# A change to a kernel

A Trainium2 kernel in raw Bass. Each change is traced through the code before it is run; then its result is given, and at the end why.

## The inputs

From the reference program:

~~~python
D_MODEL = 1024
BATCH = 1
SEQ = 256
DEPTH = 1
EPS = 1e-6
CONV_WIDTH = 4
N_BRANCHES = 3
GMLP_WIDTH = D_MODEL
GMLP_GROUPS = 8
GMLP_GROUP_DIM = GMLP_WIDTH // GMLP_GROUPS
GMLP_CHUNK = 128
LRU_WIDTH = D_MODEL
LRU_HEADS = 8
LRU_HEAD_DIM = LRU_WIDTH // LRU_HEADS
LRU_C = 8.0
SSD_WIDTH = D_MODEL
SSD_HEAD_DIM = 64
SSD_HEADS = SSD_WIDTH // SSD_HEAD_DIM
SSD_GROUPS = 4
SSD_HEADS_PER_GROUP = SSD_HEADS // SSD_GROUPS
SSD_STATE = 128
SSD_CHUNK = 128
SSD_CONV_DIM = SSD_WIDTH + 2 * SSD_GROUPS * SSD_STATE
MLP_HIDDEN = 4 * D_MODEL
GMLP_IN = 2 * GMLP_WIDTH
LRU_IN = 2 * LRU_WIDTH
SSD_IN = SSD_WIDTH + SSD_CONV_DIM + SSD_HEADS
GATE_IN = N_BRANCHES * D_MODEL
D_IN = GMLP_IN + LRU_IN + SSD_IN + GATE_IN
SPLIT_POINTS = (GMLP_IN,
                GMLP_IN + LRU_IN,
                GMLP_IN + LRU_IN + SSD_WIDTH,
                GMLP_IN + LRU_IN + SSD_WIDTH + SSD_CONV_DIM,
                GMLP_IN + LRU_IN + SSD_IN)
HEAD_DIM = 64
ATT_HEADS = 8
D_FF = 2816
def setup_inputs(seed=0):
    out = dict(first_inputs(seed))
    for name, value in second_inputs(seed + 1).items():
        if name != "x":
            out[name + "_2"] = value
    return out
def setup_inputs(seed=0):
    import zlib
    import numpy as np
    out = dict(_drawn_inputs(seed))
    spreads = {}
    factors = {'lru_b_r': 8.0,
     'lru_b_i': 6.653,
     'rwkv_w2_2': 2.798,
     'rwkv_k_k_2': 2.768,
     'rwkv_lnx_w_2': 3.679,
     'rwkv_lnx_b_2': 22.2,
     'ffn2_post_g_2': 3.543,
     'attn_out_g_2': 2.824,
     'rwkv_r_k_2': 2.892}
    for name, (base, spread) in spreads.items():
        noise = np.random.default_rng([zlib.crc32(name.encode()), seed]).standard_normal(out[name].shape)
        drawn = base * np.exp(spread * noise) if base else spread * noise
        out[name] = __import__('jax').numpy.asarray(drawn.astype(out[name].dtype))
    for name, factor in factors.items():
        out[name] = (out[name] * factor).astype(out[name].dtype)
    return out
~~~

## The kernel

This version passes the check below. Parts that the changes do not touch are left out, as marked.

~~~python
from contextlib import ExitStack
import numpy as np
import concourse.bass as bass
from concourse import mybir
F32 = mybir.dt.float32
F32R = mybir.dt.float32r
BF16 = mybir.dt.bfloat16
ALU = mybir.AluOpType
ACT = mybir.ActivationFunctionType
AX_X = mybir.AxisListType.X
P = 128
T = 256
D = 1024
KB = D // P
# ... lines 15 to 17 left out
TILE = KB * P
EPS = 1e-6
GN_EPS = 64e-5
SSD_HEADS = 16
# ... lines 22 to 54 left out
def plan():
    segments, start = [], 0
    def seg(name, dram, first, n, operand, kt=KB):
# ... lines 58 to 64 left out
    seg("xb", "w_in", 16, 8, "hn")
# ... lines 66 to 101 left out
def tiles(eng, n, peel=False, unroll=False):
    if unroll:
# ... lines 104 to 117 left out
        yield i, i % RING, i // RING
def at(eng, i, size=1):
    return bass.ds(i * size, size)
class Steps:
    def __init__(self, eng, sem):
        self.eng, self.sem, self.n = eng, sem, 0
    def do(self, ins):
        ins.then_inc(self.sem, 1)
        self.n += 1
    def settle(self, back=0):
        self.eng.wait_ge(self.sem, self.n - back)
SMALL_EVENTS = (
    "x_in consts_in late_in lru_w_in step_v step_a sq rms_mm rms_sqrt hi_ready lo_ready tiles_used evacuated "
    "act_out op_ready zeroed ssd_silu conv_done rs_col_mm dt_mm rs_ready sp_z sp_exp sp_ln sp_u adt acs_mm acs "
    "ds_exp xs_tr xs_ev b_tr b_ev cb_mm cbm xdec st_mm st_ev rb_mm e_min e_exp ex_exp mt ce y_mm y_ev "
    "yz gn_sq gn_mm gn_sqrt gn_done "
    "v_sum_mm v_cent v_sq v_var_mm v_sqrt v_scaled v_norm v_tr v_ev gws mix_mm mix_ev "
    "merged lru_conv ri_mm ri_sig lru_at lru_q lru_sqrt lru_done ssd_done "
    "hid_t hid_w "
    "x_final "
    "rope_in att_in rwkv_in masks_in shifted lora_in w_mm w_sig a_mm a_sig g_mm g_ev kk_sq kk_mm kk_sqrt "
    "lw_scan l_ex ex_exp2 n_exp p_exp bonus_in bonus_mm rope_mm rope_ev "
    "vt_tr vt_ev s_mm s_ev s_red s_exp p_tr p_ev o_mm o_sq o_sqrt o_fin o_tr "
    "v_tok_mm v_tok_ev kka cb_made cbaq_made y_att_ev prod_mm la_ev nt_ev qb_ev ac_ev qc_ev nt_in ct_ev bt_ev tc_first "
    "ttc_first u_mm u_ev t_mm t_ev tt_mm tt_ev bonus_ev y_taken "
    "x_mm x_ev sa_mm sa_ev yy_mm ss_mm ss_ev y_sq y_sqrt y_norm y_fm out_done"
).split()
def allocate(nc, ctx):
    k = Kit()
    k.nc = nc
    def sb(name, shape, dtype=F32):
        return ctx.enter_context(nc.sbuf_tensor(name, shape, dtype))
    k.raw = sb("raw_ring", [P, RING, TILE])
    k.whi = sb("weight_hi", [P, RING, TILE], F32R)
    k.wlo = sb("weight_lo", [P, RING, TILE], F32R)
    k.x = sb("x_stream", [P, KB, T])
    k.cols = sb("cols", [P, NCOLS])
    k.ones = sb("ones", [P, P])
    k.ident = sb("ident", [P, P])
    k.tri = sb("tri", [P, P])
    k.blk = sb("block_ones", [P, P])
    k.rs = sb("rs", [P, T])
    k.sd = sb("sd", [P, T])
    k.eps = sb("eps", [P, 2])
    k.rv = sb("rv", [P, T])
    k.wdt = sb("dt_weight", [P, KB, 16])
    k.wdt_hi = sb("dt_weight_hi", [P, KB, 16], F32R)
    k.wdt_lo = sb("dt_weight_lo", [P, KB, 16], F32R)
    k.pre = sb("pre", [P, RING, T])
    k.small = sb("small", [P, 640])
    arena_floats = 22592
    arena_at = -(-nc.sbuf_base // 32) * 32
    k.arena = sb("arena", [P, arena_floats + 6 * KB * T])
    k.operand = {}
    for n, name in enumerate(("A", "B0", "B1")):
        off = arena_at + 4 * (arena_floats + 2 * n * KB * T)
        k.operand[name] = [
            nc.alloc_sbuf_tensor_at(f"operand_{name}_{part}", [P, KB, T], F32R, offset=off + 4 * h * KB * T)
# ... lines 176 to 182 stand in the diff
    k.s = {name: ctx.enter_context(nc.semaphore(name)) for name in SMALL_EVENTS}
    k.segs = {g.name: g for g in plan()}
    k.total = sum(g.n for g in k.segs.values())
    k.made, n = {}, 0
    for name, blocks, buf in OPERANDS:
        k.made[name] = Operand(n, blocks, k.operand[buf])
        n += blocks
    last_use = {}
    for name, _, buf in OPERANDS:
        k.made[name].free = last_use.get(buf, 0)
        last_use[buf] = max([g.start + g.n for g in k.segs.values() if g.operand == name], default=0)
    k.act_before, k.act_after, n = {}, {}, 0
    for name, blocks in ACT_SEGMENTS:
        k.act_before[name], n = n, n + blocks
        k.act_after[name] = n
    def region(start, blocks, width=T):
        return k.arena[:, start:start + blocks * width].rearrange("p (b t) -> p b t", b=blocks)
    pad = T + 3
# ... lines 201 to 207 stand in the diff
    k.v = region(10288, 8)
    k.u = region(12336, 8)
    k.xb_pad = region(2048, 8, pad)
    k.gt = region(14384, 8)
    k.g = region(16432, 8)
    k.mt = region(16432, 2)
    k.ex = region(16432 + 512, 2, P)
    k.ce = region(16432 + 768, 2, P)
    k.gn_sq = k.gt
    k.vt = region(4144, NCH, D)
    k.m = region(18480, 8)
    k.cbm = region(18480, NCH * GROUPS, P)
    k.bt = k.arena[:, 18480 + 1024:18480 + 1536]
    k.e = region(18480 + 1536, 2)
    k.gn_rs = k.arena[:, 18480:18480 + 512]
    k.gmix = k.arena[:, 18480 + 512:18480 + 1024]
    k.gn_sd = region(18480 + 1024, 2, 512)
    k.wr = region(20528, 8, P)
    k.wi = region(21552, 8, P)
    k.gws = region(20528, 8, P)
    k.bs = region(21552, 8, P)
    k.xb = k.v
    k.r = region(4144, 8)
    k.i = region(4144 + 2048, 8)
    k.a = region(0, 8)
    k.t = region(2048, 8)
    k.sq0 = k.v
    k.sq = k.g
    k.f = k.z
    k.hid = k.v
    k.sg = k.u
    k.stack = sb("stacked_identity", [P, RC])
    k.us = region(0, 15)
    k.upad = region(3840, 15, T + 2)
    k.qkv = region(7712, 12)
    k.gout = region(3072, 4)
    k.lw = region(4096, 8)
    k.kk = region(6144, 4)
    k.reset = k.arena[:, 20000:21024]
    k.bv = region(1024, 4)
    k.y_att = region(10784, 4)
    k.ia = region(11808, 8)
    k.lc = region(13856, 8)
    k.lx = region(15904, 8)
    k.en = region(17952, 8)
    k.kd = region(20000, 8)
    tail = arena_floats
    k.cbaq = k.arena[:, tail + 4096:tail + 12288].rearrange("p (w d b t) -> p w d b t", w=4, d=2, b=AB)
    k.att_v = region(tail, NCH, 512)
    k.att_s = region(tail + 1024, 2, 512)
    k.att_p = region(tail + 2048, 2, 512)
    k.att_o = region(tail + 3072, NCH, 512)
    k.att_mask = region(22048, 2)
    units = lambda start: region(start, 8, RC)
    k.vtok = k.arena[:, 4096:5120].rearrange("p (c b v) -> p c b v", b=AB, c=NRC)
    k.masks = k.arena[:, 5120:6144]
    k.levels = k.masks.rearrange("p (d m t) -> p d m t", d=2, m=8)
    k.nt, k.tc, k.uc = ([units(7680 + 1536 * lane + 512 * n) for lane in range(2)] for n in range(3))
# ... lines 266 to 268 left out
    k.ysq = k.arena[:, 2560:3072].rearrange("p (c b v) -> p c b v", b=AB, c=2)
# ... lines 270 to 272 left out
    k.lora = k.arena[:, tail + 10240:tail + 11776].rearrange("p (w n) -> p w n", w=3)
# ... lines 274 to 292 left out
        self.acs = s[:, 416:448]
# ... lines 294 to 300 left out
def sync_program(k, sp, a, out):
    for seg in k.segs.values():
# ... lines 303 to 314 left out
def gpsimd_program(k, pool):
# ... lines 316 to 321 left out
    before_rwkv = k.segs["out_2"].start + RING - 1
# ... lines 323 to 330 left out
def dense(k, pe, name, peel=False, unroll=False, after=None):
    seg = k.segs[name]
    op = k.made[seg.operand]
    mm = k.nc.tensor.matmul
    for i, j, _ in tiles(pe, seg.n, peel or seg.start == 0, unroll):
        slot = (seg.start + j) % RING
        pe.wait_ge(k.s["lo_ready"], i + (seg.start + 1))
        if seg.start or not isinstance(i, int) or i >= RING:
            pe.wait_ge(k.s["evacuated"], i + (seg.start - RING + 1))
        w_hi, w_lo, ps = k.whi[:, slot, :], k.wlo[:, slot, :], k.slots[slot][:, 0:T]
        for b in range(seg.kt):
            if j == 0:
                pe.wait_ge(k.s["op_ready"], op.base + b + 1)
            n = slice(b * P, (b + 1) * P)
            mm(ps, w_hi[:, n], op.hi[:, b, :], start=b == 0, stop=False)
            mm(ps, w_hi[:, n], op.lo[:, b, :], start=False, stop=False)
            last = mm(ps, w_lo[:, n], op.hi[:, b, :], start=False, stop=b == seg.kt - 1)
        last.then_inc(k.s["tiles_used"], 1)
        if after and isinstance(i, int):
            after(i)
def column_sums(k, src, blocks, bank, weights=None):
    for b in range(blocks):
        last = k.nc.tensor.matmul(bank, (weights or k.ones)[:], src[:, b, :], start=b == 0, stop=b == blocks - 1)
    return last
def tensor_program(k, pe):
    s, mm, c = k.s, k.nc.tensor.matmul, Small(k)
    pe.wait_ge(s["consts_in"], 16 * CONST_DMAS)
    norms = [0]
    def rms_sum(norm, b, src):
        pe.wait_ge(s["sq"], KB * norm + b + 1)
        last = mm(k.bank[0][:, 0:T], k.ones[:], src[:, b, :], start=b == 0, stop=b == KB - 1)
        if b == KB - 1:
            last.then_inc(s["rms_mm"], 1)
    def sums_behind_first(name, src):
        norm = norms[0]
        norms[0] += 1
        def after(i):
            if i == 0:
                for b in range(KB):
                    rms_sum(norm, b, src)
        dense(k, pe, name, peel=True, after=after)
    def sums_of_outputs(name):
        norm = norms[0]
        norms[0] += 1
        dense(k, pe, name, unroll=True, after=lambda i: rms_sum(norm, i - 2, k.sq) if i >= 2 else None)
        for b in (KB - 2, KB - 1):
            rms_sum(norm, b, k.sq)
    sums_behind_first("xbc", k.sq0)
    dense(k, pe, "z")
    for ch in range(NCH):
        last = mm(k.bank[1][:, ch:ch + 1], k.rs[:, ch * P:(ch + 1) * P], k.ident[:, 0:1], start=True, stop=True)
    last.then_inc(s["rs_col_mm"], 1)
    op = k.made["hn"]
    for ch in range(NCH):
        tok = slice(ch * P, (ch + 1) * P)
        for b in range(KB):
            ps = k.bank[2][:, ch * 16:ch * 16 + 16]
            mm(ps, op.hi[:, b, tok], k.wdt_hi[:, b, :], start=b == 0, stop=False)
            mm(ps, op.lo[:, b, tok], k.wdt_hi[:, b, :], start=False, stop=False)
            last = mm(ps, op.hi[:, b, tok], k.wdt_lo[:, b, :], start=False, stop=b == KB - 1)
    last.then_inc(s["dt_mm"], 1)
    dense(k, pe, "v")
    dense(k, pe, "u")
    pe.wait_ge(s["adt"], 1)
    mm(k.bank[1][:, 0:32], k.tri[:], c.adt, start=True, stop=True)
    mm(k.bank[1][:, 32:64], k.ones[:], c.adt, start=True, stop=True).then_inc(s["acs_mm"], 1)
    pe.wait_ge(s["ssd_silu"], 4)
    for n in range(4):
        ch, half = n // 2, n % 2
        if n >= 2:
            pe.wait_ge(s["xs_ev"], n - 1)
        for b in range(4):
            last = k.nc.tensor.transpose(k.bank[2 + n % 2][:, b * P:(b + 1) * P],
                                         k.xc[:, half * 4 + b, ch * P:(ch + 1) * P], k.ident[:])
        last.then_inc(s["xs_tr"], 1)
    pe.wait_ge(s["xs_ev"], 3)
    for g in range(GROUPS):
        last = k.nc.tensor.transpose(k.bank[2][:, g * P:(g + 1) * P], k.xc[:, 8 + g, 0:P], k.ident[:])
    last.then_inc(s["b_tr"], 1)
    for ch in range(NCH):
        if ch == 0:
            pe.wait_ge(s["xs_ev"], 4)
        else:
            pe.wait_ge(s["b_ev"], 1)
        for g in range(GROUPS):
            tok = slice(ch * P, (ch + 1) * P)
            last = mm(k.bank[3 - ch][:, g * P:(g + 1) * P], k.xc[:, 8 + g, tok], k.xc[:, 12 + g, tok],
                      start=True, stop=True)
        last.then_inc(s["cb_mm"], 1)
    pe.wait_ge(s["xdec"], 1)
    pe.wait_ge(s["acs"], 1)
    for half in range(2):
        if half == 1:
            pe.wait_ge(s["cbm"], 2)
        for g in range(2):
            gg = half * 2 + g
            last = mm(k.bank[(1, 2)[half]][:, g * 256:(g + 1) * 256], k.bt[:, gg * P:(gg + 1) * P],
                      k.xdec[:, gg * 256:(gg + 1) * 256], start=True, stop=True)
# ... lines 429 to 446 stand in the diff
        y = k.bank[2 + b % 2]
        if h % 2 == 0 and b >= 2:
            pe.wait_ge(s["y_ev"], b - 1)
        pe.wait_ge(s["ce"], h + 1)
        mm(y[q:q + 64, 0:P], k.xdt[:, 0, h * 64:h * 64 + 64], k.mt[:, h % 2, 0:P], start=True, stop=True)
# ... lines 452 to 458 stand in the diff
    pe.wait_ge(s["act_out"], k.act_after["v"])
    pe.wait_ge(s["y_ev"], 8)
    column_sums(k, k.v, KB, k.bank[2][:, 0:T]).then_inc(s["v_sum_mm"], 1)
    dense(k, pe, "gt")
    pe.wait_ge(s["v_sq"], 2)
    column_sums(k, k.gm_sq, KB, k.bank[3][:, 0:T]).then_inc(s["v_var_mm"], 1)
    dense(k, pe, "gate_c")
    pe.wait_ge(s["gn_done"], 2)
    pe.wait_ge(s["v_norm"], KB)
    for n in range(4):
        ch, half = n // 2, n % 2
        if n >= 2:
            pe.wait_ge(s["v_ev"], n - 1)
        for b in range(4):
            last = k.nc.tensor.transpose(k.bank[n % 2][:, b * P:(b + 1) * P],
                                         k.v[:, half * 4 + b, ch * P:(ch + 1) * P], k.ident[:])
        last.then_inc(s["v_tr"], 1)
    pe.wait_ge(s["gws"], 1)
    pe.wait_ge(s["v_ev"], 4)
    for n in range(4):
        if n >= 2:
            pe.wait_ge(s["mix_ev"], n - 1)
        for g in (2 * n, 2 * n + 1):
            for ch in range(NCH):
                last = mm(k.bank[n % 2][:, (g % 2) * T + ch * P:(g % 2) * T + (ch + 1) * P],
                          k.vt[:, ch, g * P:(g + 1) * P], k.gws[:, g, :], start=True, stop=True)
        last.then_inc(s["mix_mm"], 1)
    dense(k, pe, "branch_c")
    pe.wait_ge(s["lru_w_in"], 32)
    pe.wait_ge(s["lru_conv"], 2)
    for b in range(KB):
        if b >= 2:
            pe.wait_ge(s["ri_sig"], 2 * (b - 1))
        mm(k.bank[2 + b % 2][:, 0:T], k.wr[:, b, :], k.xb[:, b, :], start=True, stop=True)
        mm(k.bank[2 + b % 2][:, T:512], k.wi[:, b, :], k.xb[:, b, :], start=True, stop=True).then_inc(s["ri_mm"], 1)
    dense(k, pe, "gate_a")
    dense(k, pe, "branch_a")
    dense(k, pe, "gate_b")
    dense(k, pe, "branch_b")
    sums_of_outputs("out")
    for c1 in range(UP_CHUNKS):
        dense(k, pe, f"mlp_up{c1}")
        if c1:
            dense(k, pe, f"mlp_down{c1 - 1}")
    sums_of_outputs(f"mlp_down{UP_CHUNKS - 1}")
    def ffn(kind):
        sums_behind_first(f"{kind}_up0", k.sq)
        for c1 in range(1, len(FF2_CHUNKS)):
            dense(k, pe, f"{kind}_up{c1}")
            dense(k, pe, f"{kind}_down{c1 - 1}")
        sums_of_outputs(f"{kind}_down{len(FF2_CHUNKS) - 1}")
    ffn("ffn1")
    sums_behind_first("rwkv_in", k.sq)
    def lora(which, src, banks, half=None):
        rows = slice(0, P) if half is None else slice(64 * half, 64 * half + 64)
        for b in range(AB):
            last = mm(banks[b // 2][:, (b % 2) * T:(b % 2 + 1) * T], k.lora[rows, which, b * P:(b + 1) * P],
# ... lines 516 to 522 left out
    dense(k, pe, "qkv")
# ... lines 524 to 527 left out
    pe.wait_ge(s["evacuated"], k.segs["qkv"].start + 12)
    for b in range(8):
        last = mm(k.slots[b // 2][:, (b % 2) * T:(b % 2 + 1) * T], k.pre[:, 2, 0:P], k.qkv[:, b, :],
# ... lines 531 to 536 left out
    s4 = k.slots
    def by_head(out, lhs, rhs, start=True, stop=True):
        for rows in (slice(0, HD), slice(HD, P)):
            last = mm(out[rows], lhs[rows], rhs[rows], start=start, stop=stop)
        return last
    pe.wait_ge(s["rope_ev"], 4)
    for ch in range(NCH):
        for b in range(AB):
            last = k.nc.tensor.transpose(k.slots[ch][:, b * P:(b + 1) * P],
                                         k.qkv[:, 8 + b, ch * P:(ch + 1) * P], k.ident[:])
        last.then_inc(s["vt_tr"], 1)
    def scores(h):
# ... lines 549 to 551 left out
        for it in range(NCH):
            last = mm(k.slots[2 + h % 2][:, it * T:(it + 1) * T], k.qkv[q:q + 64, h // 2, it * P:(it + 1) * P],
# ... lines 554 to 558 left out
    for h in range(ATT_HEADS + 1):
# ... lines 560 to 570 left out
        if h:
            g = h - 1
            pe.wait_ge(s["p_ev"], g + 1)
            for it in range(NCH):
                for jt in range(NCH):
                    last = mm(k.bank[it][:, g * 64:g * 64 + 64],
# ... lines 577 to 579 left out
        if h == 1:
            pe.wait_ge(s["kk_sq"], 1)
            for b in range(AB):
                last = mm(k.slots[b // 2][:, (b % 2) * T:(b % 2 + 1) * T], k.blk[:], k.en[:, b, :],
# ... lines 584 to 593 left out
        if h == 5:
            pe.wait_ge(s["v_tok_ev"], 2)
            pe.wait_ge(s["bonus_in"], 1)
            for b in range(AB):
                last = mm(s4[b // 2][:, (b % 2) * T:(b % 2 + 1) * T], k.blk[:], k.bonus[:, b, :],
# ... lines 599 to 602 left out
    for b in range(AB):
        for ch in range(NCH):
            last = k.nc.tensor.transpose(k.slots[b // 2][:, (b % 2) * T + ch * P:(b % 2) * T + (ch + 1) * P],
# ... lines 606 to 619 left out
    def heads(bank, u, lhs, rhs, start=True, stop=True, shared=False):
        for rows in (slice(0, HD), slice(HD, P)):
            last = mm(bank[rows, u * RC:(u + 1) * RC], lhs[rows], rhs[rows], start=start, stop=stop,
# ... lines 623 to 653 left out
        bank = k.lane[j % 2][1]
# ... lines 655 to 752 left out
def vector_evacuate(k, v, name, write, first=0, last=None):
    seg = k.segs[name]
    last = seg.n if last is None else last
    for i, j, q in tiles(v, last - first):
        slot = (seg.start + first + j) % RING
        v.wait_ge(k.s["tiles_used"], i + (seg.start + first + 1))
        write(i + first, i + (seg.start + first), j, q, k.slots[slot][:, 0:T])
def vector_to_scalar(k, v, name, first=0, last=None):
    base = k.act_before[name]
    def write(i, t, j, q, product):
        if base or not isinstance(i, int) or i >= RING:
            v.wait_ge(k.s["act_out"], i + (base - RING + 1))
        k.nc.vector.tensor_tensor(k.pre[:, (base + first + j) % RING, :], product, k.rs[:],
                                  ALU.mult).then_inc(k.s["evacuated"], 1)
    vector_evacuate(k, v, name, write, first, last)
# ... lines 768 to 800 left out
def gated_sum(k, v, gate, first=False):
    def write(i, t, j, q, product):
# ... lines 803 to 805 left out
        k.nc.vector.tensor_tensor(m if first else g, product, g, ALU.mult).then_inc(k.s["evacuated"], 1)
        if not first:
            v.wait_ge(k.s["evacuated"], t + 1)
            k.nc.vector.tensor_tensor(m, m, g, ALU.add).then_inc(k.s["merged"], 1)
    return write
def vector_program(k, v):
    s, c, nv = k.s, Small(k), k.nc.vector
# ... lines 813 to 820 left out
    make_operand(k, v, st, "hn", 0, [k.x[:, b, :] for b in range(KB)], lambda b: col(k, "norm_mix_g", b))
# ... lines 822 to 831 left out
    def padded(dst):
        def write(i, t, j, q, product):
            o = dst[:, at(v, i), 3:3 + T].rearrange("p o t -> p (o t)")
            k.nc.vector.tensor_tensor(o, product, k.rs[:], ALU.mult).then_inc(s["evacuated"], 1)
        return write
    vector_evacuate(k, v, "xbc", padded(k.xbc_pad))
    v.wait_ge(s["evacuated"], 16)
# ... lines 839 to 854 left out
    for ch in range(NCH):
        st.do(nv.scalar_tensor_tensor(c.z[:, ch * 16:ch * 16 + 16], k.bank[2][:, ch * 16:ch * 16 + 16],
                                      c.rs_col[:, ch:ch + 1], c.dtb, ALU.mult, ALU.add))
    nv.tensor_scalar(c.z[:, 32:40], k.cols[:, COLS["lru_lambda"]:COLS["lru_lambda"] + 8], -1.0, None,
                     ALU.mult).then_inc(s["sp_z"], 1)
    v.wait_ge(s["sp_z"], 1)
    st.settle()
    v.sem_inc(s["sp_z"], 1)
    vector_to_scalar(k, v, "u", 0, 4)
    v.wait_ge(s["sp_exp"], 1)
    st.do(nv.tensor_scalar(c.u, c.e, 1.0, None, ALU.add))
    st.settle()
    v.sem_inc(s["sp_u"], 1)
    st.do(nv.tensor_scalar(c.um, c.u, 1.0, None, ALU.subtract))
    st.do(nv.reciprocal(c.ru, c.u))
    st.settle(1)
    st.do(nv.tensor_tensor(c.d, c.e, c.um, ALU.subtract))
    st.settle()
    st.do(nv.tensor_tensor(c.d, c.d, c.ru, ALU.mult))
    v.wait_ge(s["sp_ln"], 1)
    st.settle()
    st.do(nv.tensor_tensor(c.ln, c.ln, c.d, ALU.add))
    st.settle()
    st.do(nv.scalar_tensor_tensor(c.sp, c.z, 0.0, c.ln, ALU.max, ALU.add))
    st.settle()
    for ch in range(NCH):
        st.do(nv.scalar_tensor_tensor(c.adt[:, ch * 16:ch * 16 + 16], c.sp[:, ch * 16:ch * 16 + 16], -1.0,
                                      c.ea, ALU.mult, ALU.mult))
    st.do(nv.tensor_scalar(c.nsp8, c.sp[:, 32:40], -8.0, None, ALU.mult))
    st.do(nv.tensor_scalar(c.psp8, c.sp[:, 32:40], 8.0, None, ALU.mult))
    st.settle()
    v.sem_inc(s["adt"], 1)
    vector_to_scalar(k, v, "u", 4, 8)
    v.wait_ge(s["acs_mm"], 1)
    st.do(nv.tensor_copy(c.acs, k.bank[1][:, 0:32]))
    st.settle()
    st.do(nv.tensor_tensor(c.dz, k.bank[1][:, 32:48], c.acs[:, 0:16], ALU.subtract))
    st.settle()
    v.sem_inc(s["acs"], 1)
    for n in range(4):
        ch, half = n // 2, n % 2
        v.wait_ge(s["xs_tr"], n + 1)
        dt = c.sp[:, ch * 16 + half * 8:ch * 16 + half * 8 + 8].unsqueeze(2).to_broadcast([P, 8, 64])
        nv.tensor_tensor(k.xdt[:, ch, half * 512:half * 512 + 512].rearrange("p (h q) -> p h q", h=8),
                         k.bank[2 + n % 2][:].rearrange("p (h q) -> p h q", h=8), dt,
                         ALU.mult).then_inc(s["xs_ev"], 1)
    v.wait_ge(s["xs_ev"], 2)
    v.wait_ge(s["ds_exp"], 1)
    nv.tensor_tensor(k.xdec.rearrange("p (h q) -> p h q", h=16), k.xdt[:, 0, :].rearrange("p (h q) -> p h q", h=16),
                     c.ds.unsqueeze(2).to_broadcast([P, 16, 64]), ALU.mult).then_inc(s["xdec"], 1)
    for ch in range(NCH):
        v.wait_ge(s["cb_mm"], ch + 1)
        nv.tensor_tensor(k.cbm[:, ch * 4:ch * 4 + 4, :], k.bank[3 - ch][:].rearrange("p (g t) -> p g t", g=4),
                         k.tri[:].unsqueeze(1).to_broadcast([P, 4, P]), ALU.mult).then_inc(s["cbm"], 1)
    v.wait_ge(s["cbm"], 2)
    cbm = k.cbm.rearrange("p (c g) t -> p c g t", c=NCH)
    def least(h):
        v.wait_ge(s["rb_mm"], h + 1)
# ... lines 913 to 919 stand in the diff
        v.wait_ge(s["y_mm"], 2 * b + 2)
        nv.scalar_tensor_tensor(k.xc[:, b, :], k.xc[:, b, :], col(k, "ssd_d", b), k.bank[2 + b % 2][:, 0:T],
                                ALU.mult, ALU.add).then_inc(s["y_ev"], 1)
# ... lines 923 to 928 stand in the diff
        g = h // 4
        v.wait_ge(s["e_exp"], h + 1)
        if h >= 2:
            v.wait_ge(s["y_mm"], h - 1)
        nv.tensor_tensor(k.mt[:, h % 2, :].rearrange("p (c t) -> p c t", c=NCH),
                         k.e[:, h % 2, :].rearrange("p (c t) -> p c t", c=NCH), cbm[:, :, g, :],
                         ALU.mult).then_inc(s["mt"], 1)
        v.wait_ge(s["ex_exp"], h + 1)
        v.wait_ge(s["mt"], h + 1)
# ... lines 938 to 946 stand in the diff
        st.settle()
        for b in range(4 * half, 4 * half + 4):
            g = (b // 2) % 2
            st.do(nv.scalar_tensor_tensor(k.z[:, b, :], k.z[:, b, :], col(k, "ssd_norm_g", b),
                                          k.gn_rs[:, g * T:(g + 1) * T], ALU.mult, ALU.mult))
        st.settle()
        v.sem_inc(s["gn_done"], 1)
        make_operand(k, v, st, "y_c", 4 * half, [k.z[:, b, :] for b in range(4 * half, 4 * half + 4)])
    v.wait_ge(s["v_sum_mm"], 1)
    st.do(nv.tensor_scalar(k.rv[:], k.bank[2][:, 0:T], 1.0 / D, None, ALU.mult))
    st.settle()
    for half in range(2):
        h4 = slice(4 * half, 4 * half + 4)
        nv.tensor_tensor(k.v[:, h4, :], k.v[:, h4, :], k.rv[:].unsqueeze(1).to_broadcast([P, 4, T]),
                         ALU.subtract).then_inc(s["v_cent"], 1)
    group_norm(0)
    vector_to_scalar(k, v, "gt", 0, 4)
    group_norm(1)
    vector_to_scalar(k, v, "gt", 4, 8)
    vector_rms(k, v, st, "v_sqrt", 1, k.rv)
    for b in range(KB):
        nv.scalar_tensor_tensor(k.v[:, b, :], k.v[:, b, :], col(k, "gmlp_ln_g", b), k.rv[:], ALU.mult,
                                ALU.mult).then_inc(s["v_scaled"], 1)
    vector_to_scalar(k, v, "gate_c")
    v.wait_ge(s["late_in"], 64)
    nv.tensor_tensor(k.gws, k.gws, k.tri[:].unsqueeze(1).to_broadcast([P, 8, P]), ALU.mult).then_inc(s["gws"], 1)
    for n in range(4):
        v.wait_ge(s["mix_mm"], n + 1)
        two = slice(2 * n, 2 * n + 2)
        nv.tensor_tensor(k.gmix[:].rearrange("p (g c t) -> p g c t", g=2, c=NCH),
                         k.bank[n % 2][:].rearrange("p (g c t) -> p g c t", g=2, c=NCH),
                         k.bs[:, two, :].unsqueeze(2).to_broadcast([P, 2, NCH, P]), ALU.add).then_inc(s["mix_ev"], 1)
        v.wait_ge(s["mix_ev"], n + 1)
        st.do(nv.tensor_tensor(k.u[:, two, :], k.u[:, two, :], k.gmix[:].rearrange("p (g t) -> p g t", g=2), ALU.mult))
        st.settle()
        make_operand(k, v, st, "y_a", 2 * n, [k.u[:, b, :] for b in (2 * n, 2 * n + 1)])
    v.wait_ge(s["v_ev"], 4)
    for half in range(2):
        conv(k, v, st, k.xb_pad, k.xb, range(4 * half, 4 * half + 4), "lru_conv_w", "lru_conv_b", 8)
        st.settle()
        v.sem_inc(s["lru_conv"], 1)
        vector_evacuate(k, v, "branch_c", gated_sum(k, v, "gate_c", first=True), 4 * half, 4 * half + 4)
    def lru(half):
        h4 = slice(4 * half, 4 * half + 4)
        v.wait_ge(s["lru_at"], 2 * half + 2)
        st.do(nv.tensor_tensor(k.i[:, h4, :], k.i[:, h4, :], k.xb[:, h4, :], ALU.mult))
        st.do(nv.tensor_tensor(k.r[:, h4, :], k.a[:, h4, :], k.a[:, h4, :], ALU.mult))
        st.settle()
        nv.scalar_tensor_tensor(k.t[:, h4, :], k.r[:, h4, :], 1.0, k.t[:, h4, :], ALU.add,
                                ALU.mult).then_inc(s["lru_q"], 1)
        v.wait_ge(s["lru_sqrt"], half + 1)
        st.do(nv.tensor_tensor(k.i[:, h4, :], k.i[:, h4, :], k.t[:, h4, :], ALU.mult))
        st.settle()
        for b in range(4 * half, 4 * half + 4):
            st.do(nv.tensor_tensor_scan(k.r[:, b, :], k.a[:, b, :], k.i[:, b, :], 0.0, ALU.mult, ALU.add))
        st.settle()
        st.do(nv.tensor_tensor(k.gt[:, h4, :], k.gt[:, h4, :], k.r[:, h4, :], ALU.mult))
        st.settle()
# ... lines 1005 to 1007 left out
    vector_evacuate(k, v, "branch_a", gated_sum(k, v, "gate_a"))
    lru(1)
    vector_to_scalar(k, v, "gate_b")
    for half in range(2):
        vector_evacuate(k, v, "branch_b", gated_sum(k, v, "gate_b"), 4 * half, 4 * half + 4)
        v.wait_ge(s["merged"], 4 * half + 4 + 8)
        make_operand(k, v, st, "merged", 4 * half, [k.m[:, b, :] for b in range(4 * half, 4 * half + 4)])
    def add_to(dst, first=False):
        def write(i, t, j, q, product):
# ... lines 1017 to 1021 left out
            ins.then_inc(s["evacuated"], 1)
        return write
    def accumulate(name, dst, first=False):
        if not first:
            v.wait_ge(s["evacuated"], k.segs[name].start)
        vector_evacuate(k, v, name, add_to(dst, first))
        v.wait_ge(s["evacuated"], k.segs[name].start + 8)
    op = k.made["hn_mlp"]
    v.wait_ge(s["tiles_used"], op.free)
    seg = k.segs["out"]
    for b, _, _ in tiles(v, seg.n, unroll=True):
        v.wait_ge(s["tiles_used"], seg.start + b + 1)
        x, hi, gain = k.x[:, b, :], op.hi[:, b, :], col(k, "norm_mlp_g", b)
        nv.tensor_tensor(x, k.slots[(seg.start + b) % RING][:, 0:T], x, ALU.add).then_inc(s["evacuated"], 1)
        v.wait_ge(s["evacuated"], seg.start + b + 1)
# ... lines 1037 to 1049 left out
    def mlp_up(chunk):
        op, base = k.made[f"mlp_hid{chunk}"], hid_done[0]
        v.wait_ge(s["tiles_used"], op.free)
        def write(i, t, j, q, product):
            nv.tensor_tensor(k.pre[:, j, :], product, k.rs[:], ALU.mult).then_inc(s["evacuated"], 1)
            v.wait_ge(s["evacuated"], t + 1)
# ... lines 1056 to 1058 left out
        vector_evacuate(k, v, f"mlp_up{chunk}", write)
# ... lines 1060 to 1067 left out
    def renew(src, gain, factor, operand=None, operand_gain=None):
        rms()
        base = renewed[0]
        if operand:
            op = k.made[operand]
            v.wait_ge(s["tiles_used"], op.free)
            renewed[0] += KB
        issued = lambda b: 0 <= b < KB
        for b in range(KB + 3):
# ... lines 1077 to 1103 left out
    def ffn_up(kind, chunk):
# ... lines 1105 to 1107 left out
        def write(i, t, j, q, product):
            e = q * 2 + j // 2
            if j % 2 == 0:
                if not isinstance(i, int) or i >= RING:
                    v.wait_ge(s["act_out"], e + (act - 1))
                nv.tensor_tensor(k.pre[:, j, :], product, k.rs[:], ALU.mult).then_inc(s["evacuated"], 1)
                return
            nv.tensor_tensor(k.pre[:, j, :], product, k.rs[:], ALU.mult).then_inc(s["evacuated"], 1)
            v.wait_ge(s["evacuated"], t + 1)
# ... lines 1117 to 1119 left out
        vector_evacuate(k, v, f"{kind}_up{chunk}", write)
# ... lines 1121 to 1140 left out
    def plain(dst, offset=0):
        def write(i, t, j, q, product):
            o = dst[:, at(v, i), offset:offset + T].rearrange("p o t -> p (o t)")
            nv.tensor_tensor(o, product, k.rs[:], ALU.mult).then_inc(s["evacuated"], 1)
        return write
    vector_evacuate(k, v, "rwkv_in", plain(k.upad, 1))
    v.wait_ge(s["evacuated"], k.segs["rwkv_in"].start + 15)
# ... lines 1148 to 1158 left out
    vector_evacuate(k, v, "qkv", plain(k.qkv), 0, 4)
    shift((4, 5, 6, 7))
    vector_evacuate(k, v, "qkv", plain(k.qkv), 4, 8)
    shift((0, 1, 2, 3))
    vector_evacuate(k, v, "qkv", plain(k.qkv), 8, 12)
# ... lines 1164 to 1215 left out
    def bonus_values():
        v.wait_ge(s["bonus_mm"], 1)
        for n in range(2):
            nv.tensor_tensor(k.bv[:, 2 * n:2 * n + 2, :], k.slots[n][:].rearrange("p (b t) -> p b t", b=2),
# ... lines 1220 to 1242 left out
    for n in range(4):
# ... lines 1244 to 1246 left out
        st.do(nv.tensor_tensor(o, k.slots[n][:].rearrange("p (b t) -> p b t", b=2), bc(k.pre[:, 1, :], 2), ALU.mult))
# ... lines 1248 to 1250 left out
    def attention_probabilities(h):
# ... lines 1252 to 1255 left out
        nv.scalar_tensor_tensor(sc, k.slots[2 + h % 2][:], HD ** -0.5, wide(k.att_mask), ALU.mult,
# ... lines 1257 to 1312 left out
    def masked(dst, bank, mask, turned=False):
# ... lines 1314 to 1396 left out
    for b in range(AB):
        last = nv.tensor_scalar(k.y_att[:, b, :], k.slots[b // 2][:, (b % 2) * T:(b % 2 + 1) * T],
# ... lines 1399 to 1437 left out
    for b in range(AB):
        st.do(nv.tensor_scalar(k.yf[:, b, :], k.slots[b // 2][:, (b % 2) * T:(b % 2 + 1) * T],
# ... lines 1440 to 1452 left out
def scalar_segment(k, act, name, work=None, first=0, last=None, every=1, unroll=False):
    seg = k.segs[name]
    last = seg.n if last is None else last
    ahead = RING - 1
    n = last - first
    if seg.start + last + ahead > k.total:
        counted = [(i, i % RING, i // RING) for i in range(n)]
    else:
        counted = tiles(act, n, seg.start + first == 0, unroll)
    for i, j, q in counted:
        t0 = seg.start + first + ahead
        if not isinstance(i, int) or t0 + i < k.total:
            slot = (t0 + j) % RING
            act.wait_ge(k.landed[slot], q * 16 + 16 * ((t0 + j) // RING + 1))
            if seg.start + first or not isinstance(i, int) or i >= 1:
                act.wait_ge(k.s["tiles_used"], i + (t0 - RING + 1))
            k.nc.scalar.activation(k.whi[:, slot, :], k.raw[:, slot, :], ACT.Copy).then_inc(k.s["hi_ready"], 1)
        if work is not None and j % every == 0:
            act.wait_ge(k.s["evacuated"], i + (seg.start + first + 1))
            work(i + first, j, q)
# ... lines 1473 to 1480 left out
            c = COLS[bias[0]] + bias[1]
            ins = k.nc.scalar.activation(o, src, func, bias=k.cols[:, bass.ds(i + c, 1)])
        ins.then_inc(k.s["act_out"], 1)
    return work
def scalar_program(k, act, a):
    s, c, na = k.s, Small(k), k.nc.scalar
    st = Steps(act, s["step_a"])
    f = na.activation
    act.dma_start(k.x[:], a["x"]).then_inc(s["x_in"], 16)
    for dst, name in ((k.cols[:], "cols"), (k.ones[:], "ones"), (k.ident[:], "ident"), (k.tri[:], "tri"),
                      (k.wdt[:], "w_dt"), (Small(k).dtb_alog, "dt_rows")):
        act.dma_start(dst, a[name]).then_inc(s["consts_in"], 16)
    for t in range(RING - 1):
        act.wait_ge(k.landed[t], 16)
        f(k.whi[:, t, :], k.raw[:, t, :], ACT.Copy).then_inc(s["hi_ready"], 1)
    act.wait_ge(s["x_in"], 16)
    norms = [0]
    def root():
        norms[0] += 1
        act.wait_ge(s["rms_mm"], norms[0])
        f(k.sd[:], k.bank[0][:, 0:T], ACT.Sqrt, bias=k.eps[:, 0:1], scale=1.0 / D).then_inc(s["rms_sqrt"], 1)
    def square(sq, src, b):
        f(sq[:, b, :], src[:, b, :], ACT.Square).then_inc(s["sq"], 1)
    act.wait_ge(s["consts_in"], 16 * CONST_DMAS)
    f(c.ea, c.alog, ACT.Exp)
    act.wait_ge(s["zeroed"], 1)
    for b in range(KB):
        square(k.sq0, k.x, b)
    root()
    for dst, name in ((k.gws, "gmlp_w"), (k.bs, "gmlp_b"), (k.blk[:], "blk"), (k.stack[:], "stack")):
        act.dma_start(dst, a[name]).then_inc(s["late_in"], 16)
    scalar_segment(k, act, "xbc")
    def silu(n):
        act.wait_ge(s["conv_done"], n + 1)
        h4 = slice(4 * n, 4 * n + 4)
        f(k.xc[:, h4, :], k.xc[:, h4, :], ACT.Silu).then_inc(s["ssd_silu"], 1)
    for half in range(2):
        silu(half)
        scalar_segment(k, act, "z", scalar_function(k, act, "z", ACT.Silu, k.z), 4 * half, 4 * half + 4)
    for half in range(2):
        silu(2 + half)
        scalar_segment(k, act, "v", scalar_function(k, act, "v", ACT.Gelu_apprx_tanh, k.v), 4 * half, 4 * half + 4)
    act.wait_ge(s["sp_z"], 2)
    st.do(f(c.ab, c.z, ACT.Abs))
    st.settle()
    f(c.e, c.ab, ACT.Exp, scale=-1.0).then_inc(s["sp_exp"], 1)
    scalar_segment(k, act, "u", scalar_function(k, act, "u", ACT.Gelu_apprx_tanh, k.u), 0, 4)
    act.wait_ge(s["sp_u"], 1)
    f(c.ln, c.u, ACT.Ln).then_inc(s["sp_ln"], 1)
    scalar_segment(k, act, "u", scalar_function(k, act, "u", ACT.Gelu_apprx_tanh, k.u), 4, 8)
    act.wait_ge(s["acs"], 1)
    f(c.ds, c.dz, ACT.Exp).then_inc(s["ds_exp"], 1)
    act.wait_ge(s["b_tr"], 1)
    f(k.bt, k.bank[2][:], ACT.Copy).then_inc(s["b_ev"], 1)
    for half in range(2):
        act.wait_ge(s["st_mm"], half + 1)
        f(k.state[:, half * 512:half * 512 + 512], k.bank[(1, 2)[half]][:], ACT.Copy).then_inc(s["st_ev"], 1)
    for h in range(SSD_HEADS):
# ... lines 1539 to 1550 stand in the diff
    for half in range(2):
        h4 = slice(4 * half, 4 * half + 4)
        act.wait_ge(s["v_cent"], half + 1)
        f(k.gm_sq[:, h4, :], k.v[:, h4, :], ACT.Square).then_inc(s["v_sq"], 1)
    scalar_segment(k, act, "gt", scalar_function(k, act, "gt", ACT.Gelu_apprx_tanh, k.gt))
    act.wait_ge(s["v_var_mm"], 1)
    f(k.sd[:], k.bank[3][:, 0:T], ACT.Sqrt, bias=k.eps[:, 0:1], scale=1.0 / D).then_inc(s["v_sqrt"], 1)
    for b in range(KB):
        act.wait_ge(s["v_scaled"], b + 1)
        f(k.v[:, b, :], k.v[:, b, :], ACT.Identity, bias=col(k, "gmlp_ln_b", b)).then_inc(s["v_norm"], 1)
    scalar_segment(k, act, "gate_c", scalar_function(k, act, "gate_c", ACT.Sigmoid, k.g, ("b_gate", 16)))
    for n in range(4):
        act.wait_ge(s["v_tr"], n + 1)
        ch, half = n // 2, n % 2
        f(k.vt[:, ch, half * 512:half * 512 + 512], k.bank[n % 2][:], ACT.Copy).then_inc(s["v_ev"], 1)
    act.wait_ge(s["mix_mm"], 4)
    act.wait_ge(s["mix_ev"], 4)
    act.dma_start(k.wr, a["lru_w_r"]).then_inc(s["lru_w_in"], 16)
    act.dma_start(k.wi, a["lru_w_i"]).then_inc(s["lru_w_in"], 16)
    scalar_segment(k, act, "branch_c")
    for b in range(KB):
        act.wait_ge(s["ri_mm"], b + 1)
        f(k.r[:, b, :], k.bank[2 + b % 2][:, 0:T], ACT.Sigmoid, bias=col(k, "lru_b_r", b)).then_inc(s["ri_sig"], 1)
        f(k.i[:, b, :], k.bank[2 + b % 2][:, T:512], ACT.Sigmoid, bias=col(k, "lru_b_i", b)).then_inc(s["ri_sig"], 1)
    act.wait_ge(s["ri_sig"], 16)
    for half in range(2):
        for b in range(4 * half, 4 * half + 4):
            na_a = f(k.a[:, b, :], k.r[:, b, :], ACT.Exp, scale=c.nsp8[:, b:b + 1])
            na_t = f(k.t[:, b, :], k.r[:, b, :], ACT.Tanh, scale=c.psp8[:, b:b + 1])
        na_a.then_inc(s["lru_at"], 1)
        na_t.then_inc(s["lru_at"], 1)
        scalar_segment(k, act, "gate_a", scalar_function(k, act, "gate_a", ACT.Sigmoid, k.g, ("b_gate", 0)),
                       4 * half, 4 * half + 4)
    def lru_root(half):
        h4 = slice(4 * half, 4 * half + 4)
        act.wait_ge(s["lru_q"], half + 1)
        f(k.t[:, h4, :], k.t[:, h4, :], ACT.Sqrt).then_inc(s["lru_sqrt"], 1)
    lru_root(0)
    scalar_segment(k, act, "branch_a")
    lru_root(1)
    scalar_segment(k, act, "gate_b", scalar_function(k, act, "gate_b", ACT.Sigmoid, k.g, ("b_gate", 8)))
    scalar_segment(k, act, "branch_b")
    finals = [0]
    def squares_of_outputs(name, src):
        scalar_segment(k, act, name, lambda i, j, q: square(k.sq, src, i), unroll=True)
        root()
    squares_of_outputs("out", k.x)
    def norm_of_stream():
        for b in range(KB):
            finals[0] += 1
            act.wait_ge(s["x_final"], finals[0])
            square(k.sq, k.x, b)
        root()
    for chunk in range(UP_CHUNKS):
        scalar_segment(k, act, f"mlp_up{chunk}")
        if chunk:
            scalar_segment(k, act, f"mlp_down{chunk - 1}")
    squares_of_outputs(f"mlp_down{UP_CHUNKS - 1}", k.x)
# ... lines 1609 to 1618 left out
    act.wait_ge(s["tiles_used"], k.segs["ffn1_down2"].start + 8)
# ... lines 1620 to 1641 left out
        last = f(k.gout[:, 2 * n:2 * n + 2, :], k.bank[n][:].rearrange("p (b t) -> p b t", b=2), ACT.Copy)
    last.then_inc(s["g_ev"], 1)
    for ch in range(NCH):
        act.wait_ge(s["vt_tr"], ch + 1)
        f(k.att_v[:, ch, :], k.slots[ch][:], ACT.Copy).then_inc(s["vt_ev"], 1)
    sm = k.small
    for h in range(ATT_HEADS):
        act.wait_ge(s["s_red"], h + 1)
        for it in range(NCH):
            x = k.att_s[:, h % 2, it * T:(it + 1) * T]
            last = f(x, x, ACT.Exp, bias=sm[:, 80 + 2 * h + it:81 + 2 * h + it],
                     accum_out=sm[:, 96 + 2 * h + it:97 + 2 * h + it])
        last.then_inc(s["s_exp"], 1)
        if h == 2:
            act.wait_ge(s["kk_mm"], 1)
            for n in range(2):
                last = f(k.en[:, 4 + 2 * n:6 + 2 * n, :], k.slots[n][:].rearrange("p (b t) -> p b t", b=2), ACT.Sqrt)
# ... lines 1659 to 1662 left out
        if h == 5:
            act.wait_ge(s["v_tok_mm"], 1)
            for n in range(2):
                f(k.vtok[:, 2 * n:2 * n + 2].rearrange("p c b v -> p (c b v)"), k.slots[n][:],
                  ACT.Copy).then_inc(s["v_tok_ev"], 1)
    act.wait_ge(s["l_ex"], 1)
    f(k.en, k.lc, ACT.Exp, scale=-1.0).then_inc(s["n_exp"], 1)
    f(k.lx, k.lx, ACT.Exp).then_inc(s["ex_exp2"], 1)
    act.wait_ge(s["n_exp"], 1)
    f(k.lc, k.lc, ACT.Exp).then_inc(s["p_exp"], 1)
# ... lines 1673 to 1732 left out
        before = (s < r) if d == 0 else (s > r)
# ... lines 1734 to 1776 left out
def layouts(i):
    w = i["w_in"][0]
    o_z, o_xbc, o_dt = 4096, 5120, 7168
    h = {
        "x": i["x"][0].T.reshape(KB, P, T).transpose(1, 0, 2),
        "w_in": np.concatenate([weight_tiles(w[:, :o_dt]), weight_tiles(w[:, o_dt + 16:])]),
        "w_dt": w[:, o_dt:o_dt + 16].reshape(KB, P, 16).transpose(1, 0, 2),
# ... lines 1784 to 1813 left out
def kernel(**inputs):
# ... lines 1815 to 1819 left out
    out = nc.dram_tensor("out_x", (P, KB, T), F32, kind="ExternalOutput").ap()
# ... lines 1821 to 1823 left out
    return np.ascontiguousarray(y.transpose(1, 0, 2).reshape(D, T).T)[None]
~~~

## The check

Each version is built for the chip and then run in the instruction-level simulator with its race detector on. The run must end, and the outputs must be finite and agree with the reference within bounds. A version can fail by a data race, a semaphore race, a deadlock, NaN or inf, wrong values, a read of memory that it has not written, or a refusal by the build. The simulator fills memory that was never written with NaN and refuses most reads of bytes that still belong to an earlier tile. The race detector takes semaphore waits and drains, with what follows from them, as order. Queue order serves between TensorE's matmuls and transposes, except in the row-tile case below; on another engine it does not order a compute instruction's write after an earlier compute instruction's read, whatever the distance. It also counts as data races, when nothing orders them, two engines on one PSUM bank and 32-partition quadrant, reads included; two matmuls from different row tiles of one tiling mode into one bank and quadrant; and two Pool instructions in which different Q7 cores both read or both write the same 16 partitions, the cores being counted from each operand's start partition. A wait on an engine's compute instruction covers its earlier compute instructions. Most reads of SBUF or PSUM bytes last written under another tensor's name are refused, padding included.

## Change 1, to the kernel above

~~~diff
--- before.py
+++ after.py
@@ -176,7 +176,7 @@
             for h, part in enumerate(("hi", "lo"))]
     k.slots = [ctx.enter_context(nc.psum_tensor(f"product{i}", [P, 512], F32)) for i in range(RING)]
     k.bank = [ctx.enter_context(nc.psum_tensor(f"bank{i}", [P, 512], F32)) for i in range(4)]
-    k.decay_bank = k.bank[0:2] + k.slots[0:2]
+    k.decay_bank = k.bank[0:2]
     k.lane = [k.bank[0:3], k.slots[0:3]]
     k.chain_bank, k.y_bank = k.bank[3], k.slots[3]
     k.landed = [ctx.enter_context(nc.semaphore(f"landed{i}")) for i in range(RING)]
@@ -201,7 +201,7 @@
     k.xbc_pad = region(0, 16, pad)
     k.xdt = region(0, NCH, D)
     k.xdec = k.arena[:, 2048:3072]
-    k.state = k.arena[:, 3072:4096]
+    k.state = k.arena[:, arena_floats + 2 * KB * T:arena_floats + 2 * KB * T + D]
     k.gm_sq = region(0, 8)
     k.xc = region(4144, 16)
     k.z = region(8240, 8)
@@ -429,18 +429,15 @@
         last.then_inc(s["st_mm"], 1)
     pe.wait_ge(s["st_ev"], 2)
     def rb(h):
-        if h >= 4:
-            pe.wait_ge(s["e_min"], h - 3)
-            pe.wait_ge(s["ex_exp"], h - 3)
+        if h >= 2:
+            pe.wait_ge(s["e_min"], h - 1)
+            pe.wait_ge(s["ex_exp"], h - 1)
         for ch in range(NCH):
-            last = mm(k.decay_bank[h % 4][:, ch * P:(ch + 1) * P],
+            last = mm(k.decay_bank[h % 2][:, ch * P:(ch + 1) * P],
                       c.adt[:, ch * 16 + h:ch * 16 + h + 1].to_broadcast([P, P]), k.tri[:],
                       start=True, stop=True)
         last.then_inc(s["rb_mm"], 1)
-    pe.wait_ge(s["evacuated"], k.segs["u"].start + 8)
-    rb(0)
-    rb(1)
-    for h in range(SSD_HEADS):
+    def head(h):
         if h + 2 < SSD_HEADS:
             rb(h + 2)
         b, q = h // 2, 64 * (h % 2)
@@ -452,7 +449,12 @@
         mm(y[q:q + 64, P:T], k.xdt[:, 1, h * 64:h * 64 + 64], k.mt[:, h % 2, P:T], start=True, stop=False)
         mm(y[q:q + 64, P:T], k.state[:, h * 64:h * 64 + 64], k.ce[:, h % 2, :], start=False,
            stop=True).then_inc(s["y_mm"], 1)
-    dense(k, pe, "xb")
+    def two_heads(i):
+        head(2 * i)
+        head(2 * i + 1)
+    rb(0)
+    rb(1)
+    dense(k, pe, "xb", unroll=True, after=two_heads)
     for g in range(GROUPS):
         pe.wait_ge(s["gn_sq"], g + 1)
         column_sums(k, k.gn_sq[:, 2 * g:2 * g + 2, :], 2, k.bank[g // 2][:, (g % 2) * T:(g % 2 + 1) * T]).then_inc(s["gn_mm"], 1)
@@ -913,7 +915,7 @@
         if h >= 2:
             v.wait_ge(s["e_exp"], h - 1)
         for ch in range(NCH):
-            last = nv.tensor_scalar(k.e[:, h % 2, ch * P:(ch + 1) * P], k.decay_bank[h % 4][:, ch * P:(ch + 1) * P],
+            last = nv.tensor_scalar(k.e[:, h % 2, ch * P:(ch + 1) * P], k.decay_bank[h % 2][:, ch * P:(ch + 1) * P],
                                     c.acs[:, ch * 16 + h:ch * 16 + h + 1], 0.0, ALU.subtract, ALU.min)
         last.then_inc(s["e_min"], 1)
     def y_out(b):
@@ -923,6 +925,7 @@
         v.wait_ge(s["y_ev"], b + 1)
         nv.tensor_tensor(k.z[:, b, :], k.z[:, b, :], k.xc[:, b, :], ALU.mult).then_inc(s["yz"], 1)
     least(0)
+    nv.memset(k.xb_pad[:, :, 0:3], 0.0)
     for h in range(SSD_HEADS):
         if h + 1 < SSD_HEADS:
             least(h + 1)
@@ -938,9 +941,9 @@
         nv.tensor_tensor(k.ce[:, h % 2, :], k.xc[:, 12 + g, P:T], k.ex[:, h % 2, :], ALU.mult).then_inc(s["ce"], 1)
         if h % 2 == 1 and h >= 3:
             y_out(h // 2 - 1)
+        if h % 2 == 1:
+            vector_evacuate(k, v, "xb", padded(k.xb_pad), h // 2, h // 2 + 1)
     y_out(7)
-    nv.memset(k.xb_pad[:, :, 0:3], 0.0)
-    vector_evacuate(k, v, "xb", padded(k.xb_pad))
     def group_norm(half):
         v.wait_ge(s["gn_sqrt"], half + 1)
         st.do(nv.reciprocal(k.gn_rs[:], k.gn_sd[:, half, :]))
@@ -1539,12 +1542,13 @@
         act.wait_ge(s["e_min"], h + 1)
         if h >= 2:
             act.wait_ge(s["ce"], h - 1)
-        f(k.ex[:, h % 2, :], k.decay_bank[h % 4][:, P:T], ACT.Exp).then_inc(s["ex_exp"], 1)
+        f(k.ex[:, h % 2, :], k.decay_bank[h % 2][:, P:T], ACT.Exp).then_inc(s["ex_exp"], 1)
         f(k.e[:, h % 2, :], k.e[:, h % 2, :], ACT.Exp).then_inc(s["e_exp"], 1)
+        if h % 2 == 1:
+            scalar_segment(k, act, "xb", None, h // 2, h // 2 + 1)
     for g in range(GROUPS):
         act.wait_ge(s["yz"], 2 * g + 2)
         f(k.gn_sq[:, 2 * g:2 * g + 2, :], k.z[:, 2 * g:2 * g + 2, :], ACT.Square).then_inc(s["gn_sq"], 1)
-    scalar_segment(k, act, "xb")
     for half in range(2):
         act.wait_ge(s["gn_mm"], 2 * half + 2)
         f(k.gn_sd[:, half, :], k.bank[half][:], ACT.Sqrt, bias=k.eps[:, 0:1], scale=1.0 / 256).then_inc(s["gn_sqrt"], 1)
~~~

### Trace

1. The diff, in order.
   - `decay_bank` shrinks from `bank[0:2] + slots[0:2]` to `bank[0:2]`.
   - `k.state` moves from arena floats 3072:4096 to `arena_floats + 2*KB*T`, 1024 wide.
   - `rb(h)` waits at `h >= 2` for `e_min` and `ex_exp` of `h - 1`, index `h % 2`. The wait on `evacuated` for u is removed, and the head body becomes `head(h)`.
   - `dense("xb")` is unrolled, with `two_heads` after each tile.
   - `least` indexes `h % 2`. The `xb_pad` memset moves behind `least(0)`, and one xb tile is evacuated per odd head.
   - ScalarE reads `decay_bank[h % 2]` and runs one xb tile of `scalar_segment` per odd head. The old whole segment goes.

2. Geometry. Four `bank` tensors and the `slots` fill PSUM; `decay_bank[h % 4]` over `k.slots[0:2]` and `k.slots[3]` put RING at 4. `seg.start` for xb is called S. Tile S+i uses slot (S+i)%4.

3. Who holds the new state bytes? `arena_floats + 2*KB*T` is 22592 + 4096 = 26688, so state is floats 26688 to 27712. The operand loop puts B0 hi at `4 * (arena_floats + 2 * n * KB * T)` with n = 1, which is the same start, 2048 floats. The arena is 22592 + 12288 = 34880 floats, so state is in bounds. ScalarE writes it through `f(k.state[...], ...)` and TensorE reads it under the same arena name after `st_ev` 2.

4. Can an operand live in B0 meanwhile? xb reads `hn`, made at the start. The `OPERANDS` table is left out. `hn` stays live through gates and branches while y_c, y_a and others are made, so it needs a buffer of its own; the name A fits, but this is not printed. The next operand made is `y_c`, in `group_norm`, after `v.wait_ge(s["gn_sqrt"], half + 1)`. That comes after `gn_mm`, which TensorE issues after all 16 heads. Every state read therefore precedes that write, whichever B buffer y_c takes.

5. The old place of state and xdec under `xb_pad`. `region(2048, 8, 259)` covers 2048 to 4120. `xdt` is 0 to 2048 and stays live, with no overlap. `xdec` is 2048 to 3072, read by the state matmuls. Could the early memset hit xdec before they finish? `least(0)` waits for `rb_mm` 1, and `rb(0)` follows those matmuls on TensorE; matmuls complete in program order by the Trainium skill's TensorE page. The memset follows that wait. The old conv input `xbc_pad` (0 to 4144) was consumed before `conv_done`, then `ssd_silu`, then TensorE, so the same wait orders it. `xc` starts at 4144, above 4120.

6. Bank reuse in `rb`. Bank 0: h = 0, then h = 2 waits `e_min` 1 and `ex_exp` 1, exactly the two readers of head 0. At h = 7: `e_min` 6 and `ex_exp` 6, so head 5 on bank 1 is read. At h = 15: 14 and 14, head 13. Do VectorE and ScalarE collide in one bank? ScalarE waits `e_min` h+1 before reading, and `least(h+2)` waits for `rb(h+2)`, which waits for `ex_exp` h+1. The PSUM page's per bank and quadrant rule is kept.

7. First use of banks 0 and 1. Bank 1 held `acs` and the first state half; TensorE has waited `acs` and `st_ev` 2. Bank 0 held the rms sum, read by ScalarE long before `st_ev`, and that wait covers its earlier instructions. The removed `evacuated` wait protected slots 0 and 1, no longer written by `rb`. Slot writes in xb keep their own wait, `evacuated` ≥ i + S - 3, the evacuation of tile S+i-4.

8. TensorE against VectorE, first trips. TensorE: rb(0), rb(1), xb tile 0, head 0 with rb(2), head 1 with rb(3). VectorE: least(0), memset, h=0 with least(1), h=1 with least(2), which needs `rb_mm` 3 from head 0. rb(2) needs `e_min` 1, already made. After h=1 VectorE evacuates tile 0, waiting `tiles_used` S+1, given before head 0. At h=3, least(4) needs rb(4) in head 2, behind xb tile 1. That tile waits `evacuated` S-2, a u tile, already satisfied.

9. Middle and last. xb tile 4 waits `evacuated` S+1, given at VectorE h=1. xb tile 7 waits S+4, given after h=7. VectorE h=7 needs least(8), so rb(8) in head 6, behind xb tile 3. No cycle. Head 4 waits `y_ev` 1, from `y_out(0)` at h=3, which needs `y_mm` 2 from heads 0 and 1. Head 14 waits `y_ev` 6, from `y_out(5)` at h=13; least(14) there needs rb(14) in head 12. At h=15 there is no further `least`; `y_out(6)` needs `y_mm` 14, then tile 7's `tiles_used` S+8 was given before head 14. `y_out(7)` follows.

10. ScalarE casts. With first = b and n = 1, t0 = S+b+3, slot (S+b+3)%4, and the wait is `tiles_used` ≥ S+b, which frees tile S+b-1 in that slot. For b = 0 that is u's last tile; for b = 7 it is S+6, xb tile 6, done before head 12. TensorE tile 3 needs the cast issued after ScalarE h=1, while TensorE has finished heads 0 to 5 before it. Tiles S to S+2 were cast during u. After b = 7 the lookahead stands at S+10, as the whole segment left it, and `gt` continues from there.

11. Does `tiles` cope with n = 1? Its non-unrolled body is left out. It is already used with 15, so remainders exist, and `at` accepts integers. `after` fires because unrolled i is an integer.

12. Later readers. The LRU conv of `xb_pad` follows `v_ev` 4, behind TensorE's `gt` and `gate_c` waits on `evacuated`, so the memset and all eight evacuations are covered. `gn_mm` writes banks 0 and 1 after `gn_sq`, behind ScalarE's last `ex` read; VectorE's last `least` lies before `e_min` 16, on which ScalarE waited. `gm_sq` (0 to 2048) remains after all xdt reads.

13. Weighing. The riskiest new access is state inside B0 hi, followed by early writes to `xb_pad`. The first is closed by the `gn_sqrt` wait before y_c is made, with `hn` outside B0 as the remaining unprinted point. The second is closed by `rb_mm` in `least(0)`. The interleaving shows no cycle. The forecast is a pass.

Verdict before the run: it passes the check (chance of passing: 87 in 100).

### Result

The version passed the check. It also gave the right result on a Trainium2 chip.

## Why change 1 passed

A near version failed with a data race:

~~~text
RaceCondition: Single-core race (core 0)
WRITE(arena) without proper synchronization with prior op READ(arena) which is PE instruction #1049, but this WRITE is only synchronized with PE instructions through #1048.
Prior Instruction I-8082 :  PE Matmult wait:S[acs]>=1 out=[dt.float32@bank1_set:[[512, 128], [1, 256]]] in=[dt.float32@arena_set+2048:[[34880, 128], [1, 256]], dt.float32@arena_set+19504:[[34880, 128], [1, 128]]] start_tensor_calc=True stop_tensor_calc=True tile_size=(128, 128) tile_position=(0, 0) 
Current Instruction I-4119 : DVE Memset wait:S[cbm]>=2 out=[dt.float32@arena_set+2048:[[34880, 128], [259, 8], [1, 3]]] mode=Const constant=0 
~~~

From that version to this one:

~~~diff
--- before.py
+++ after.py
@@ -455,5 +455,5 @@
     rb(0)
     rb(1)
-    dense(k, pe, "xb", after=two_heads)
+    dense(k, pe, "xb", unroll=True, after=two_heads)
     for g in range(GROUPS):
         pe.wait_ge(s["gn_sq"], g + 1)
@@ -925,6 +925,6 @@
         v.wait_ge(s["y_ev"], b + 1)
         nv.tensor_tensor(k.z[:, b, :], k.z[:, b, :], k.xc[:, b, :], ALU.mult).then_inc(s["yz"], 1)
+    least(0)
     nv.memset(k.xb_pad[:, :, 0:3], 0.0)
-    least(0)
     for h in range(SSD_HEADS):
         if h + 1 < SSD_HEADS:
~~~

The easiest break is the move of the three-column clear of `k.xb_pad` ahead of the head loop. `region(2048, 8, pad)` starts at float 2048, where `k.xdec` (2048 to 3072) starts too, and TensorE's state matmuls read `k.xdec`.

The near version issued `nv.memset(k.xb_pad[:, :, 0:3], 0.0)` before `least(0)`. VectorE had then waited only for `cbm` 2. That reaches TensorE only as far as the last `cb_mm` matmul; the message says that the clear is synchronized through PE #1048. PE #1049 is the first state matmul: it reads arena+2048 (`k.xdec`) and arena+19504 (`k.bt`) into bank 1, and nothing held the clear behind it.

In the passing version `least(0)` comes first. Its `v.wait_ge(s["rb_mm"], h + 1)` needs `rb(0)`, which TensorE issues after all state matmuls. The rule comes from the message and the check: a cross-engine write needs a wait covering the earlier read. The Trainium skill's TensorE page adds that matmuls complete in program order.

The other difference, `unroll=True`, matters because `dense` calls `after` only if `isinstance(i, int)`. A rolled trip would likely skip its two heads; the message does not show this, and the body of `tiles` is left out.

The trace in hindsight. Step 5 decided it: it set `xdec` at 2048 to 3072 under `xb_pad` at 2048 to 4120 and closed the clear with the `rb_mm` 1 wait. The near version's race confirms that a wait reaching the state matmuls is needed, and the pass that this one serves. Recounted: 16 × 259 = 4144, state at 26688 to 27712, and tile 7 waiting for `evacuated` S+4, given at h = 7, all hold.

Step 4 rested on the unprinted `OPERANDS` table for `hn` being outside B0. Step 11 inferred the behaviour of `tiles` from left-out lines. The pass shows that neither point, nor the interleaving of steps 8 to 10, whose Pool side is also unprinted, breaks this version.

To carry over. When a clear of a padded buffer is moved earlier over arena bytes that another tensor still holds, find the last TensorE read of those bytes and check that a wait issued before the clear covers that very matmul, not the group before it. When work is hung on a per-tile callback, check that the callback fires on every trip whose work is needed.
